# A change to a kernel

A Trainium2 kernel in Tile. Each change is traced through the code before it is run; then its result is given, and at the end why.

## The inputs

From the reference program:

~~~python
D_MODEL = 1024
BATCH = 1
SEQ = 2048
DEPTH = 1
DEC_BATCH = 1
DEC_SEQ = 1024
PAST_LEN = 128
CONV_WIDTH = 512
CONV_KERNEL = 31
N_HEADS = 4
HEAD_DIM = 64
V_DIM = 2 * HEAD_DIM
ATTN_WIDTH = N_HEADS * V_DIM
QK_WIDTH = N_HEADS * 2 * HEAD_DIM
ROPE_THETA = 10000.0
Q_BLOCK = 128
ALPHA = (2.0 * DEPTH) ** 0.25
BETA = (8.0 * DEPTH) ** -0.25
LN_EPS = 1e-5
SPLIT_SIZES = (CONV_WIDTH, CONV_WIDTH, CONV_WIDTH,
               QK_WIDTH, QK_WIDTH, ATTN_WIDTH,
               ATTN_WIDTH,
               D_MODEL, D_MODEL)
IN_WIDTH = sum(SPLIT_SIZES)
SPLIT_POINTS = tuple(int(v) for v in np.cumsum(SPLIT_SIZES)[:-1])
kernel_name = "hybrid_conformer_diffattn_encoder"
_first_inputs = setup_inputs
_narrow_inputs = setup_inputs
~~~

The reference program's inputs, by name, type and shape:

~~~text
x_prompt: float32 [1, 2048, 1024]
x_sample: float32 [1, 1024, 1024]
w_in: float32 [1, 1024, 5632]
b_in: float32 [1, 5632]
conv_dw: float32 [1, 31, 512]
conv_dw_b: float32 [1, 512]
conv_ln_g: float32 [1, 512]
conv_ln_b: float32 [1, 512]
w_conv_proj: float32 [1, 512, 1024]
b_conv_proj: float32 [1, 1024]
lam_q1: float32 [1, 64]
lam_k1: float32 [1, 64]
lam_q2: float32 [1, 64]
lam_k2: float32 [1, 64]
subln_g: float32 [1, 128]
w_attn_o: float32 [1, 512, 1024]
w_out: float32 [1, 1024, 1024]
b_out: float32 [1, 1024]
ln_g: float32 [1, 1024]
ln_b: float32 [1, 1024]
~~~

## The kernel

This version passes the check below.

~~~python
import math
from collections import defaultdict
from contextlib import ExitStack
import numpy as np
import concourse.bass as bass
import concourse.tile as tile
from concourse import mybir
from concourse._compat import with_exitstack
F32 = mybir.dt.float32
F32R = mybir.dt.float32r
AF = mybir.ActivationFunctionType
ALU = mybir.AluOpType
PSUM = bass.MemoryType.PSUM
DRAM = bass.MemoryType.DRAM
P = 128
DM = 1024
KT = DM // P
CW = 512
CT = CW // P
TAPS = 31
HALO = (TAPS - 1) // 2
NH = 4
HD = 64
TB = 1024
LENS = (2048, 1024)
LAM_INIT = 0.8 - 0.6 * math.exp(-0.3 * 0)
ALPHA = 2.0 ** 0.25
EPS = 1e-5
SCALE = 1.0 / math.sqrt(HD)
KAPPA = 2.0 ** -11
LAGS = (7, 5)
NE = 8
NST = NH * sum(LENS) // P
ROOT_MAX = 1.8446742e19
GLU_A, GLU_B, CGATE, Q, K, V, AGATE, MCONV, MATTN = 0, 2, 4, 6, 8, 10, 12, 14, 18
@with_exitstack
def encoder_kernel(ctx: ExitStack, tc: tile.TileContext, t: dict):
    nc = tc.nc
    const = ctx.enter_context(tc.tile_pool(name="const", bufs=1))
    dram = ctx.enter_context(tc.tile_pool(name="dram", bufs=1, space=DRAM))
    def cload(name, shape, src=None):
        s = const.tile(shape, F32, name=name)
        nc.scalar.dma_start(s, t[name] if src is None else src)
        return s
    bin_sb = cload("b_in_cols", [P, 44])
    dw_sb = cload("conv_dw", [P, CT, TAPS])
    cvec = cload("conv_vecs", [P, 3, CT])
    bcp = cload("b_conv_proj", [P, KT])
    subg = cload("subln_g", [P, 1])
    ident = cload("ident", [P, P])
    lamv = cload("lam", [P, 4, HD], bass.AP(
        tensor=t["lam"].tensor, offset=t["lam"].offset, ap=[[0, P], [HD, 4], [1, HD]]))
    ones_c = const.tile([P, P], F32, name="ones_c")
    nc.vector.memset(ones_c, 1.0 / CW)
    ones1 = const.tile([P, 1], F32, name="ones1")
    nc.vector.memset(ones1, 1.0)
    eps_t = const.tile([P, 1], F32, name="eps_t")
    nc.vector.memset(eps_t, EPS)
    zeros = const.tile([P, HALO], F32, name="zeros")
    nc.vector.memset(zeros, 0.0)
    lprod = const.tile([P, 2, HD], F32, name="lprod")
    nc.vector.tensor_mul(lprod, lamv[:, 0:4:2, :], lamv[:, 1:4:2, :])
    lsum = const.tile([P, 2], F32, name="lsum")
    nc.vector.reduce_sum(lsum, lprod, axis=mybir.AxisListType.X)
    nc.vector.tensor_scalar_min(lsum, lsum, 85.0)
    lexp = const.tile([P, 2], F32, name="lexp")
    nc.scalar.activation(lexp, lsum, AF.Exp)
    neglam = const.tile([P, 1], F32, name="neglam")
    nc.vector.tensor_sub(neglam, lexp[:, 1:2], lexp[:, 0:1])
    nc.vector.tensor_scalar_add(neglam, neglam, -LAM_INIT)
    nc.vector.tensor_scalar(neglam, neglam, 1e30, -1e30, op0=ALU.min, op1=ALU.max)
    lscale = const.tile([P, 1], F32, name="lscale")
    nc.vector.tensor_scalar(lscale, neglam, -1.0, 1.0, op0=ALU.mult, op1=ALU.max)
    nc.vector.tensor_max(lscale, lscale, neglam)
    nc.vector.reciprocal(lscale, lscale)
    kscale = const.tile([P, 1], F32, name="kscale")
    nc.vector.tensor_scalar_mul(kscale, lscale, KAPPA)
    thr = const.tile([P, 1], F32, name="thr")
    nc.vector.tensor_scalar_mul(thr, lscale, ROOT_MAX)
    nc.vector.tensor_mul(thr, thr, thr)
    epsl = const.tile([P, 1], F32, name="epsl")
    nc.vector.tensor_scalar_mul(epsl, lscale, math.sqrt(EPS))
    nc.vector.tensor_mul(epsl, epsl, epsl)
    nc.vector.tensor_scalar_max(epsl, epsl, 1e-35)
    gsub = const.tile([P, 1], F32, name="gsub")
    nc.vector.tensor_scalar_mul(gsub, subg, 1.0 - LAM_INIT)
    qd, kd, vd, sd, ud, cgd, agd, mcd, mad, ogd, ssqd, rrd = ([] for _ in range(12))
    for g, L in enumerate(LENS):
        qd.append([dram.tile([2, P, L], F32, name=f"qd{g}_{h}") for h in range(NH)])
        kd.append([dram.tile([2, P, L], F32, name=f"kd{g}_{h}") for h in range(NH)])
        vd.append(dram.tile([2, L // P, P, CW], F32, name=f"vd{g}"))
        sd.append([dram.tile([P, L], F32, name=f"sd{g}_{i}") for i in range(CT)])
        ud.append([dram.tile([P, L + 2 * HALO], F32, name=f"ud{g}_{i}") for i in range(CT)])
        cgd.append([dram.tile([P, L], F32, name=f"cgd{g}_{i}") for i in range(CT)])
        agd.append([dram.tile([P, L], F32, name=f"agd{g}_{i}") for i in range(CT)])
        mcd.append([dram.tile([P, L], F32, name=f"mcd{g}_{i}") for i in range(KT)])
        mad.append([dram.tile([P, L], F32, name=f"mad{g}_{i}") for i in range(KT)])
        ssqd.append(dram.tile([NH * L // P, P], F32, name=f"ssqd{g}"))
        rrd.append(dram.tile([NH, L], F32, name=f"rrd{g}"))
        ogd.append([dram.tile([P, L], F32, name=f"ogd{g}_{i}") for i in range(NH)])
    def split(pool, tag, src, shape, bufs, lo_engine=None):
        hi = pool.tile(shape, F32R, name=tag + "h", bufs=bufs)
        lo = pool.tile(shape, F32R, name=tag + "l", bufs=bufs)
        nc.scalar.activation(hi, src, AF.Copy)
        (lo_engine or nc.vector).tensor_sub(lo, src, hi.bitcast(F32))
        return hi, lo
    def mm3(ps, a, b, first, last):
        (ah, al), (bh, bl) = a, b
        nc.tensor.matmul(ps, ah, bh, start=first, stop=False)
        nc.tensor.matmul(ps, al, bh, start=False, stop=False)
        nc.tensor.matmul(ps, ah, bl, start=False, stop=last)
    with ExitStack() as st:
        pool = lambda **k: st.enter_context(tc.tile_pool(reuse_waits="tile", **k))
        xp = pool(name="a_x", bufs=9)
        evm = pool(name="a_evm", bufs=3)
        wp = pool(name="a_w", bufs=2)
        ld = pool(name="a_ld", bufs=4)
        cv = pool(name="a_cv", bufs=1)
        ev = pool(name="a_ev", bufs=5)
        psA = pool(name="a_ps", bufs=3, space=PSUM)
        psB = pool(name="a_ps2", bufs=2, space=PSUM)
        def load_raw(src):
            raw = ld.tile([P, TB], F32, name="raw")
            nc.sync.dma_start(raw, src)
            return raw
        def w_tiles():
            return [wp.tile([P, KT, 256], F32R, name=n) for n in ("wh", "wl")]
        def split_w(w, k0, k1, raw):
            hi, lo = (x[:, k0:k1] for x in w)
            raw = raw.rearrange("p (k f) -> p k f", f=256)
            nc.scalar.activation(hi, raw, AF.Copy)
            nc.gpsimd.tensor_sub(lo, raw, hi.bitcast(F32))
        def load_w(c):
            w = w_tiles()
            for i in (0, 4):
                split_w(w, i, i + 4, load_raw(t["w_in"][c, :, i:i + 4]))
            return w
        def conv_chunk(g, n):
            t0 = n * 512
            acc = cv.tile([P, CT, 512], F32, name="acc")
            for c0 in range(0, CT, 2):
                us = []
                for c in (c0, c0 + 1):
                    u = cv.tile([P, 512 + 2 * HALO], F32, name="uc", bufs=3)
                    nc.sync.dma_start(u, ud[g][c][:, t0:t0 + 512 + 2 * HALO])
                    us.append(u)
                for k in range(TAPS):
                    for c in (c0, c0 + 1):
                        src = us[c - c0][:, k:k + 512]
                        if k == 0:
                            nc.vector.tensor_scalar(acc[:, c], src, dw_sb[:, c, 0:1], cvec[:, 0, c:c + 1],
                                                    op0=ALU.mult, op1=ALU.add)
                        else:
                            nc.vector.scalar_tensor_tensor(acc[:, c], src, dw_sb[:, c, k:k + 1], acc[:, c],
                                                           op0=ALU.mult, op1=ALU.add)
                        yield
            tmp = lambda: cv.tile([P, 512], F32, name="cvtmp", bufs=4)
            sm, sm2 = tmp(), tmp()
            nc.gpsimd.tensor_add(sm, acc[:, 0], acc[:, 1])
            nc.gpsimd.tensor_add(sm2, acc[:, 2], acc[:, 3])
            nc.gpsimd.tensor_add(sm, sm, sm2)
            for _ in range(4):
                yield
            mean = psB.tile([P, 512], F32, name="psB")
            nc.tensor.matmul(mean, ones_c, sm, start=True, stop=True)
            for _ in range(3):
                yield
            for c in range(CT):
                nc.vector.tensor_sub(acc[:, c], acc[:, c], mean)
                yield
            for c in range(CT):
                s = cv.tile([P, 512], F32, name="cvsq", bufs=2)
                nc.scalar.activation(s, acc[:, c], AF.Square)
                if c:
                    nc.gpsimd.tensor_add(s, q2, s)
                q2 = s
                yield
            for _ in range(4):
                yield
            var = psB.tile([P, 512], F32, name="psB")
            nc.tensor.matmul(var, ones_c, q2, start=True, stop=True)
            sd_, rs = tmp(), tmp()
            nc.scalar.activation(sd_, var, AF.Sqrt, bias=eps_t)
            for _ in range(3):
                yield
            nc.vector.reciprocal(rs, sd_)
            for _ in range(5):
                yield
            for c in range(CT):
                nc.vector.tensor_mul(acc[:, c], acc[:, c], rs)
                sg = cv.tile([P, 512], F32, name="cvsq", bufs=2)
                nc.scalar.activation(sg, acc[:, c], AF.Sigmoid, bias=cvec[:, 2, c:c + 1], scale=cvec[:, 1, c:c + 1])
                nc.vector.tensor_scalar(acc[:, c], acc[:, c], cvec[:, 1, c:c + 1], cvec[:, 2, c:c + 1],
                                        op0=ALU.mult, op1=ALU.add)
                nc.gpsimd.tensor_mul(acc[:, c], acc[:, c], sg)
                nc.sync.dma_start(sd[g][c][:, t0:t0 + 512], acc[:, c])
                yield
        convs = []
        def pump(n):
            while n and convs:
                if next(convs[0], "end") == "end":
                    convs.pop(0)
                else:
                    n -= 1
        order = [GLU_B, GLU_A, GLU_B + 1, GLU_A + 1, K, CGATE, K + 1, CGATE + 1, Q, AGATE, Q + 1, AGATE + 1, V, V + 1]
        order += list(range(MCONV, MCONV + 4)) + list(range(MATTN, MATTN + 4))
        def etile():
            return ev.tile([P, TB], F32, name="ev")
        class Block:
            def __init__(self, bi):
                self.bi, (self.g, self.b) = bi, blocks[bi]
                self.xs, self.glub = [], {}
                g, L, p0 = self.g, LENS[self.g], self.b * TB
                self.cos, self.sin = (cv.tile([P, TB], F32, name=n) for n in ("cos", "sin"))
                nc.sync.dma_start(self.cos, t["cos"][:, p0:p0 + TB])
                nc.sync.dma_start(self.sin, t["sin"][:, p0:p0 + TB])
                if self.b == 0:
                    for c in range(CT):
                        nc.sync.dma_start(ud[g][c][:, 0:HALO], zeros)
                        nc.sync.dma_start(ud[g][c][:, HALO + L:], zeros)
        def evac(B, c, j, ps):
            g, f, t0 = B.g, 2 * c + j, B.b * TB
            bias = bin_sb[:, f:f + 1]
            if c in (GLU_B, GLU_B + 1):
                B.glub[j] = s = etile()
                nc.scalar.activation(s, ps, AF.Sigmoid, bias=bias)
            elif c in (GLU_A, GLU_A + 1):
                s = B.glub[j]
                nc.vector.scalar_tensor_tensor(s, ps, bias, s, op0=ALU.add, op1=ALU.mult)
                nc.sync.dma_start(ud[g][2 * (c - GLU_A) + j][:, HALO + t0:HALO + t0 + TB], s)
            elif c in (CGATE, CGATE + 1, AGATE, AGATE + 1):
                s = etile()
                nc.scalar.activation(s, ps, AF.Sigmoid, bias=bias)
                nc.vector.scalar_tensor_tensor(s, ps, bias, s, op0=ALU.add, op1=ALU.mult)
                dst, i = (cgd, 2 * (c - CGATE) + j) if c < AGATE else (agd, 2 * (c - AGATE) + j)
                nc.sync.dma_start(dst[g][i][:, t0:t0 + TB], s)
            elif c >= MCONV:
                s = evm.tile([P, TB], F32, name="evm")
                nc.scalar.activation(s, ps, AF.Sigmoid, bias=bias)
                dst, i = (mcd, 2 * (c - MCONV) + j) if c < MATTN else (mad, 2 * (c - MATTN) + j)
                nc.sync.dma_start(dst[g][i][:, t0:t0 + TB], s)
            else:
                h = 2 * (c - (Q if c < K else K)) + j
                q, sw, qc = etile(), etile(), etile()
                nc.scalar.activation(q, ps, AF.Identity, bias=bias)
                nc.vector.scalar_tensor_tensor(qc, ps, bias, B.cos, op0=ALU.add, op1=ALU.mult)
                for a in range(4):
                    d = a ^ 1
                    nc.sync.dma_start(sw[d * 32:(d + 1) * 32], q[a * 32:(a + 1) * 32])
                nc.gpsimd.tensor_mul(sw, sw, B.sin)
                nc.gpsimd.tensor_add(qc, qc, sw)
                nc.scalar.activation(sw.bitcast(F32R), qc, AF.Copy)
                nc.vector.tensor_sub(qc, qc, sw)
                dst = qd if c < K else kd
                nc.sync.dma_start(dst[g][h][0, :, t0:t0 + TB], sw)
                nc.sync.dma_start(dst[g][h][1, :, t0:t0 + TB], qc)
        def evac_v(B, c, t4, ps):
            o = (c - V) * 256
            vt, vh = etile(), etile()
            vt4, vh4 = (x.rearrange("p (t e) -> p t e", e=256) for x in (vt, vh))
            for i in range(4):
                nc.vector.tensor_add(vt4[:, i], ps[:, i * 256:(i + 1) * 256], bv[:, o:o + 256])
            nc.scalar.activation(vh.bitcast(F32R), vt, AF.Copy)
            nc.vector.tensor_sub(vt, vt, vh)
            for i, x in enumerate((vh4, vt4)):
                r = B.b * 8 + t4 * 4
                nc.sync.dma_start(vd[B.g][i, r:r + 4, :, o:o + 256].rearrange("t p e -> p t e"), x)
        def load_x(raw):
            hi = xp.tile([P, TB], F32R, name="xh")
            lo = xp.tile([P, TB], F32R, name="xl")
            nc.scalar.activation(hi, raw, AF.Copy)
            nc.vector.tensor_sub(lo, raw, hi.bitcast(F32))
            return hi, lo
        def mm(B, ps, w, j, k):
            for a, x in ((0, 0), (0, 1), (1, 0)):
                for n in range(2):
                    nc.tensor.matmul(ps[:, n * 512:(n + 1) * 512], w[a][:, k, j * P:(j + 1) * P],
                                     B.xs[k][x][:, n * 512:(n + 1) * 512],
                                     start=k == 0 and a == 0 and x == 0, stop=k == KT - 1 and a == 1)
        blocks = [(0, 0), (0, 1), (1, 0)]
        seq = [(bi, c) for bi in range(len(blocks)) for c in order]
        ws, xs = [w_tiles()], []
        for k in range(KT):
            if k % 4 == 0:
                raw = ld.tile([P, TB], F32, name="raw")
            part = raw[:, k % 4 * 256:(k % 4 + 1) * 256]
            nc.sync.dma_start(part, t["w_in"][order[0], :, k])
            split_w(ws[0], k, k + 1, part)
            xs.append(load_x(load_raw(t["xT"][0, :, k, :])))
        B = Block(0)
        B.xs = xs
        bv = cv.tile([P, CW], F32, name="bv")
        nc.sync.dma_start(bv, bass.AP(tensor=t["b_v"].tensor, offset=t["b_v"].offset, ap=[[0, P], [1, CW]]))
        for si, (bi, c) in enumerate(seq):
            w = ws.pop(0)
            last, first = c == order[-1], c == order[0]
            if si + 1 < len(seq):
                ws.append(load_w(seq[si + 1][1]))
            rate = 6 if bi == 0 else 11
            if c in (V, V + 1):
                for t4 in range(TB // P // 4):
                    ps = psA.tile([P, TB], F32, name="psA")
                    for tt in range(4):
                        tk = (t4 * 4 + tt) * P
                        for k in range(KT):
                            mm3(ps[:, tt * 256:(tt + 1) * 256], [x[:, tk:tk + P] for x in B.xs[k]],
                                [x[:, k] for x in w], k == 0, k == KT - 1)
                        pump(rate // 4)
                    evac_v(B, c, t4, ps)
            elif last or first:
                nxt = []
                raws = [load_raw(t["xT"][bi + 1, :, k, :]) for k in range(2)] if last and bi + 1 < len(blocks) else []
                pss = [psA.tile([P, TB], F32, name="psA") for _ in range(2)]
                for k in range(KT):
                    for j in range(2):
                        mm(B, pss[j], w, j, k)
                    if raws:
                        nxt.append(load_x(raws[k]))
                        if k + 2 < KT:
                            raws.append(load_raw(t["xT"][bi + 1, :, k + 2, :]))
                for j in range(2):
                    evac(B, c, j, pss[j])
                pump(2 * rate)
                if nxt:
                    B = Block(bi + 1)
                    B.xs = nxt
            else:
                for j in range(2):
                    ps = psA.tile([P, TB], F32, name="psA")
                    for k in range(KT):
                        mm(B, ps, w, j, k)
                    evac(B, c, j, ps)
                    pump(rate)
            if c == GLU_A + 1:
                todo = [0, 1] if B.g else ([0] if B.b == 0 else [1, 2, 3])
                convs += [conv_chunk(B.g, n) for n in todo]
        pump(10 ** 6)
    stats = const.tile([P, NST], F32, name="stats")
    col0 = [h * LENS[0] // P for h in range(NH)], [NH * LENS[0] // P + h * LENS[1] // P for h in range(NH)]
    def factors(g, pool, ps):
        n = NH * LENS[g] // P
        s0, s1, f = (pool.tile([NH * 16, P], F32, name=x, bufs=1)[:n] for x in ("ssq", "rs0", "fac"))
        nc.sync.dma_start(s0, ssqd[g])
        nc.tensor.transpose(ps[:n, :P], stats[:, col0[g][0]:col0[g][0] + n], ident)
        nc.vector.reciprocal(s1, ps[:n, :P])
        for _ in range(2):
            nc.vector.scalar_tensor_tensor(s0, s1, 1.0 / KAPPA, s0, op0=ALU.mult, op1=ALU.mult)
        nc.vector.tensor_scalar(f, s0, 1.0 / P, epsl[:n], op0=ALU.mult, op1=ALU.add)
        nc.vector.reciprocal(f, f)
        nc.vector.tensor_scalar(s0, s0, thr[:n], lscale[:n], op0=ALU.is_le, op1=ALU.mult)
        nc.vector.tensor_mul(s1, s1, s0)
        nc.scalar.activation(f, f, AF.Sqrt)
        nc.vector.tensor_mul(f, f, s1)
        nc.sync.dma_start(rrd[g].rearrange("h (t q) -> (h t) q", q=P), f)
    class Rows:
        def __init__(self, g, b):
            self.g, self.b, self.t0 = g, b, b * 512
            self.ins, self.gates, self.m, self.x, self.st = {"u": [], "o": []}, [], [], [], []
    def prepare(R, kind):
        g, r = R.g, slice(R.t0, R.t0 + 512)
        dst = R.ins[kind]
        loaded = []
        for i in range(CT + 2):
            if i >= 2:
                x1, x2, *rb = loaded.pop(0)
                if kind == "u":
                    nc.vector.tensor_mul(x1, x1, x2)
                else:
                    nc.vector.scalar_tensor_tensor(x1, x1, gsub, x2, op0=ALU.mult, op1=ALU.mult)
                    nc.vector.tensor_mul(x1, x1, rb[0])
                dst.append(split(cin if kind == "u" else mp, kind, x1, [P, 512], 4))
            if i < CT:
                src = [d[g][i][:, r] for d in {"u": (sd, cgd), "o": (ogd, agd)}[kind]]
                if kind == "o":
                    src.append(rrd[g][i, r].partition_broadcast(P))
                loaded.append([cin.tile([P, 512], F32, name=n, bufs=2) for n in ("x1", "x2", "rb")[:len(src)]])
                for x, y in zip(loaded[-1], src):
                    nc.sync.dma_start(x, y)
            yield
    rows = [Rows(g, b) for g, L in enumerate(LENS) for b in range(L // 512)]
    cin_stack = ExitStack()
    cw = ctx.enter_context(tc.tile_pool(name="c_w", bufs=1, reuse_waits="tile"))
    wres = {n: [cw.tile([P, CT, DM], F32R, name=n + x) for x in "hl"] for n in ("w_conv_proj", "w_attn_o")}
    with ExitStack() as st:
        pool = lambda **k: st.enter_context(tc.tile_pool(reuse_waits="tile", **k))
        sm = pool(name="b_sm", bufs=4)
        ap_ = pool(name="b_at", bufs=2)
        vp = pool(name="b_v", bufs=6)
        ep = pool(name="b_e", bufs=NE)
        kv_stack = ExitStack()
        kvp = kv_stack.enter_context(tc.tile_pool(name="b_kv", bufs=2, side="right", reuse_waits="tile"))
        psS = pool(name="b_s", bufs=2, space=PSUM)
        psT = pool(name="b_t", bufs=2, space=PSUM)
        psO = pool(name="b_o", bufs=2, space=PSUM)
        class Head:
            def __init__(self, g, h):
                self.km, self.vv = {}, {}
                for hf in range(LENS[g] // 1024):
                    r = slice(hf * 1024, (hf + 1) * 1024)
                    for c in range(2):
                        self.km[c, hf] = kk = kvp.tile([P, 1024], F32R, name="km", bufs=6)
                        for i in range(2):
                            nc.sync.dma_start(kk.bitcast(F32)[i * HD:(i + 1) * HD], kd[g][h][i, c * HD:(c + 1) * HD, r])
                for hf in range(LENS[g] // 1024):
                    for i in range(2):
                        self.vv[hf, i] = vx = vp.tile([P, 8, P], F32R, name="vv")
                        nc.sync.dma_start(vx.bitcast(F32), vd[g][i, hf * 8:hf * 8 + 8, :, h * P:(h + 1) * P]
                                          .rearrange("t p e -> p t e"))
        class Pair:
            def __init__(self, g, h, qp):
                self.g, self.h, self.qp, self.L = g, h, qp, LENS[g]
                self.steps, self.lag = self.L // 256, LAGS[g]
                self.at, self.e, self.mx = 10 ** 6, {}, {}
                self.col = col0[g][h] + 2 * qp
            def load(self, head):
                self.km, self.vv = head.km, head.vv
                self.qt = []
                for c in range(2):
                    for i in range(2):
                        qq = kvp.tile([P, 256], F32R, name=f"qq{c}{i}", bufs=2)
                        for r in range(2):
                            nc.sync.dma_start(qq.bitcast(F32)[r * HD:(r + 1) * HD, :],
                                              qd[self.g][self.h][i, c * HD:(c + 1) * HD, self.qp * 256:self.qp * 256 + 256])
                        self.qt.append(qq)
        def score(p, j, c, hf):
            if hf == 0:
                if c == 0 or p.L == 2048:
                    p.tile = ep.tile([P, 2048], F32, name="e")
                p.e[j, c] = p.tile[:, c * p.L % 2048:][:, :p.L]
                p.mx[j, c] = sm.tile([P, 2], F32, name="mx")
            mx = p.mx[j, c]
            s = psS.tile([P, 1024], F32, name="s")
            for n in range(2):
                for i in range(2):
                    nc.tensor.matmul(s[:, n * 512:(n + 1) * 512], p.qt[2 * c + i][:, j * P:(j + 1) * P],
                                     p.km[c, hf][:, n * 512:(n + 1) * 512], start=i == 0, stop=i == 1)
            nc.vector.tensor_scalar(p.e[j, c][:, hf * 1024:(hf + 1) * 1024], s, -SCALE,
                                    mx[:, hf - 1:hf] if hf else None, op0=ALU.mult, op1=ALU.min,
                                    accum_out=mx[:, hf:hf + 1])
        def soften(p, j, c):
            nh = p.L // 1024
            e = p.e[j, c]
            if c == 0:
                sc = stats[:, p.col + j:p.col + j + 1]
            else:
                sc = sm.tile([P, 1], F32, name="ssum")
            nc.scalar.activation(e, e, AF.Exp, bias=p.mx[j, c][:, nh - 1:nh], scale=-1.0, accum_out=sc)
            return sc
        def combine(p, j, sc):
            e, e0 = p.e[j, 1], p.e[j, 0]
            cc = sm.tile([P, 1], F32, name="cc")
            nc.vector.reciprocal(cc, sc)
            nc.gpsimd.tensor_mul(cc, cc, stats[:, p.col + j:p.col + j + 1])
            nc.gpsimd.tensor_scalar(e, e, cc, neglam, op0=ALU.mult, op1=ALU.mult)
            nc.gpsimd.tensor_add(e0, e0, e)
        def turn(p, kg):
            tp = psT.tile([P, 512], F32, name="tp").rearrange("p (a b) -> p a b", a=2)
            for i in range(2):
                for j in range(2):
                    kt = kg * 2 + i
                    nc.tensor.transpose(tp[:, i, j * P:(j + 1) * P], p.e[j, 0][:, kt * P:(kt + 1) * P], ident)
            ah = ap_.tile([P, 2, 256], F32R, name="ah")
            nc.scalar.activation(ah, tp, AF.Copy)
            return tp, ah
        def rest(tp, ah):
            al = ap_.tile([P, 2, 256], F32R, name="al")
            nc.vector.tensor_sub(al, tp, ah.bitcast(F32))
            return al
        def product(p, kg, ah, al):
            if kg == 0:
                p.ops = psO.tile([P, 512], F32, name="ops")
            for i in range(2):
                kt = kg * 2 + i
                mm3(p.ops[:, :256], (p.vv[kt // 8, 0][:, kt % 8], p.vv[kt // 8, 1][:, kt % 8]), (ah[:, i], al[:, i]), kt == 0, kt == p.L // P - 1)
        def squares(p):
            ot = sm.tile([P, 256], F32, name="ot", bufs=2)
            nc.scalar.activation(ot, p.ops[:, :256], AF.Copy)
            nc.sync.dma_start(ogd[p.g][p.h][:, p.qp * 256:p.qp * 256 + 256], ot)
            sq = sm.tile([P, 256], F32, name="sq", bufs=2)
            nc.scalar.activation(sq, ot, AF.Square, scale=kscale)
            return sq
        def sums(p, sq):
            row = sm.tile([1, 256], F32, name="row", bufs=1)
            nc.tensor.matmul(p.ops[0:1, 256:512], ones1, sq, start=True, stop=True)
            nc.scalar.activation(row, p.ops[0:1, 256:512], AF.Copy)
            c = p.col - col0[p.g][0]
            nc.sync.dma_start(ssqd[p.g][c:c + 2].rearrange("a b -> (a b)").unsqueeze(0), row)
        def resident():
            for n, (hi, lo) in wres.items():
                for k in range(CT):
                    raw = sm.tile([P, DM], F32, name="wraw", bufs=1)
                    nc.sync.dma_start(raw, t[n][:, k, :])
                    yield
                    nc.scalar.activation(hi[:, k], raw, AF.Copy)
                    nc.gpsimd.tensor_sub(lo[:, k], raw, hi[:, k].bitcast(F32))
        pairs = [Pair(g, h, qp) for g in range(2) for h in range(NH) for qp in range(LENS[g] // 256)]
        todo, ready = [], []
        for p in pairs:
            todo += [(p, j, c, hf) for j in range(2) for c in range(2) for hf in range(p.L // 1024)]
            ready += [(p, i) for i in range(p.steps)]
        eng = mybir.EngineType
        with tc.manual_schedule(engines={eng.PE, eng.DVE, eng.Activation, eng.Pool}):
            pieces = resident()
            cin = None
            now, kv, before, live = 0, {}, None, [0]
            kv[0, 0] = Head(0, 0)
            pairs[0].load(kv[0, 0])
            early, mid, late = defaultdict(list), defaultdict(list), defaultdict(list)
            while todo or ready or before or mid or late:
                now += 1
                for f in early.pop(now, ()):
                    f()
                if todo and (todo[0][3] or live[0] < NE):
                    p, j, c, hf = todo.pop(0)
                    live[0] += hf == 0 and (c == 0 or p.L == 2048)
                    if (j, c, hf) == (0, 0, 0):
                        nxt = pairs.index(p) + 1
                        if nxt < len(pairs):
                            x = pairs[nxt]
                            if (x.g, x.h) not in kv:
                                kv[x.g, x.h] = Head(x.g, x.h)
                            x.load(kv[x.g, x.h])
                    score(p, j, c, hf)
                    if (j, c, hf) == (1, 1, p.L // 1024 - 1):
                        p.at = now + p.lag
                    if hf == p.L // 1024 - 1:
                        def f(p=p, j=j, c=c, now=now):
                            sc = soften(p, j, c)
                            if c == 1:
                                def f():
                                    combine(p, j, sc)
                                    live[0] -= p.L == 2048
                                late[now + 2].append(f)
                        mid[now + 1].append(f)
                for again in range(2):
                    cur = None
                    if ready and ready[0][0].at + ready[0][1] <= now:
                        w, kg = ready.pop(0)
                        cur = w, kg, *turn(w, kg)
                        live[0] -= kg == w.steps - 1 and 2
                    if not again:
                        for f in mid.pop(now, ()):
                            f()
                    if before:
                        product(*before)
                        w, kg = before[:2]
                        if kg == w.steps - 1:
                            def f(w=w, now=now):
                                sq = squares(w)
                                late[now + 2].append(lambda: sums(w, sq))
                                if (w.g, w.h, w.qp) == (0, NH - 1, LENS[0] // 256 - 1):
                                    late[now + 6].append(lambda: factors(0, sm, psT.tile([P, 512], F32, name="tp")))
                            mid[now + 1].append(f)
                    before = cur and (cur[0], cur[1], cur[3], rest(*cur[2:]))
                    if not (ready and ready[0][0].at + ready[0][1] < now):
                        break
                for f in late.pop(now, ()):
                    f()
                if now % 16 == 0:
                    next(pieces, None)
                if not todo and cin is None:
                    kv_stack.close()
                    cin = cin_stack.enter_context(tc.tile_pool(name="c_in", bufs=2, side="right", reuse_waits="tile"))
                    for _ in prepare(rows[0], "u"):
                        pass
    with ExitStack() as st:
        pool = lambda **k: st.enter_context(tc.tile_pool(reuse_waits="tile", **k))
        bp = pool(name="c_b", bufs=1)
        io = pool(name="c_io", bufs=2)
        mp = pool(name="c_m", bufs=1)
        psY = pool(name="c_y", bufs=4, space=PSUM)
        psZ = pool(name="c_z", bufs=4, space=PSUM)
        def bload(name):
            s = bp.tile([P, DM], F32, name=name + "_b")
            nc.sync.dma_start(s, bass.AP(tensor=t[name].tensor, offset=t[name].offset, ap=[[0, P], [1, DM]]))
            return s
        def load_gates(R, f):
            r = slice(R.t0, R.t0 + 512)
            R.gates.append([io.tile([P, 512], F32, name=n, bufs=3) for n in ("mc", "ma")])
            for x, d in zip(R.gates[-1], (mcd, mad)):
                nc.sync.dma_start(x, d[R.g][f][:, r])
        def merge(R, meanwhile):
            for f in range(KT):
                if f + 2 < KT:
                    load_gates(R, f + 2)
                y = []
                for n, src in (("w_conv_proj", R.ins["u"]), ("w_attn_o", R.ins["o"])):
                    y.append(psY.tile([P, 512], F32, name="y"))
                    for k in range(CT):
                        mm3(y[-1], [w[:, k, f * P:(f + 1) * P] for w in wres[n]], src[k], k == 0, k == CT - 1)
                mc, ma = R.gates[f]
                nc.vector.scalar_tensor_tensor(mc, y[0], bcp[:, f:f + 1], mc, op0=ALU.add, op1=ALU.mult)
                nc.vector.tensor_mul(ma, y[1], ma)
                nc.gpsimd.tensor_add(mc, mc, ma)
                R.m.append(split(mp, "m", mc, [P, 512], KT))
                if meanwhile:
                    meanwhile.pop(0)()
                if f >= 4:
                    load_residual(R, f - 4)
        def load_residual(R, tt):
            r0 = (0 if R.g == 0 else LENS[0]) + R.t0 + tt * P
            R.x.append(io.tile([P, DM], F32, name="xr", bufs=4))
            nc.sync.dma_start(R.x[tt], t["x"][r0:r0 + P, :])
        def residual(R, tt):
            nc.vector.scalar_tensor_tensor(R.x[tt], R.x[tt], ALPHA, bo, op0=ALU.mult, op1=ALU.add)
            R.st.append(io.tile([P, 2, 6], F32, name="bst", bufs=4))
        def finish(R, tt):
            x, mv = R.x[tt], io.tile([P, 4], F32, name="mv", bufs=4)
            nc.vector.bn_aggr(mv[:, 0:2], R.st[tt])
            nc.vector.scalar_tensor_tensor(x, x, mv[:, 0:1], lg, op0=ALU.subtract, op1=ALU.mult)
            nc.scalar.activation(mv[:, 2:3], mv[:, 1:2], AF.Sqrt, bias=eps_t)
            nc.vector.reciprocal(mv[:, 3:4], mv[:, 2:3])
            nc.vector.scalar_tensor_tensor(x, x, mv[:, 3:4], lb, op0=ALU.mult, op1=ALU.add)
            nc.sync.dma_start(t["y"][R.g][R.t0 + tt * P:R.t0 + (tt + 1) * P, :], x)
        def add(R, n, tt, z):
            c = slice(n * 512, (n + 1) * 512)
            nc.vector.tensor_add(R.x[tt][:, c], R.x[tt][:, c], z)
            nc.vector.bn_stats(R.st[tt][:, n], R.x[tt][:, c])
        def w_piece(n, k, pool, tag, bufs, raw="zraw"):
            raw = cin.tile([P, 512], F32, name=raw, bufs=2)
            nc.sync.dma_start(raw, t["w_out"][:, k, n * 512:(n + 1) * 512])
            return split(pool, tag, raw, [P, 512], bufs, nc.gpsimd)
        order = [(n, k) for _ in rows for n in range(2) for k in range(KT)][:-KT]
        coming = []
        def next_piece():
            if order:
                coming.append(w_piece(*order.pop(0), io, "z", 3))
        def project(R, n, meanwhile):
            zs = [psZ.tile([P, 512], F32, name="z") for _ in range(4)]
            for k in range(KT):
                w = coming.pop(0)
                for tt in range(4):
                    mm3(zs[tt], [m[:, tt * P:(tt + 1) * P] for m in R.m[k]], w, k == 0, k == KT - 1)
                next_piece()
                for f in meanwhile[k:k + 1]:
                    f()
            for tt in range(4):
                add(R, n, tt, zs[tt])
        last = []
        def last_piece():
            k = len(last)
            last.append(w_piece(1, k, (cin, mp)[k // 4], "uo"[k // 4], 4, "x1"))
        def project_last(R):
            for tt in range(4):
                z = psZ.tile([P, 512], F32, name="z")
                for k in range(KT):
                    mm3(z, [m[:, tt * P:(tt + 1) * P] for m in R.m[k]], last[k], k == 0, k == KT - 1)
                add(R, 1, tt, z)
                finish(R, tt)
        for _ in prepare(rows[0], "o"):
            pass
        for f in range(2):
            load_gates(rows[0], f)
        for _ in range(3):
            next_piece()
        bo, lg, lb = bload("b_out"), bload("ln_g"), bload("ln_b")
        meanwhile = []
        for R, nxt in zip(rows, rows[1:] + [None]):
            merge(R, meanwhile)
            if R is rows[0]:
                factors(1, io, psY.tile([P, 512], F32, name="y"))
            steps = {kind: [lambda i=i: next(i)] * (CT + 2) if nxt else [] for kind in "uo"
                     for i in [nxt and prepare(nxt, kind)]}
            both = lambda *fs: lambda: [f() for f in fs]
            first = steps["u"] + [lambda: None] * (KT - len(steps["u"])) if nxt else [last_piece] * KT
            project(R, 0, [both(f, *([lambda tt=k - 4: residual(R, tt)] if k >= 4 else [])) for k, f in enumerate(first)])
            if nxt:
                project(R, 1, steps["o"] + [lambda f=f: load_gates(nxt, f) for f in range(2)])
                meanwhile = [lambda R=R, tt=tt: finish(R, tt) for tt in range(4)]
            else:
                project_last(R)
        cin_stack.close()
def _rope_tables():
    pos = np.arange(2048, dtype=np.float32)
    inv = (np.float32(1.0) / np.power(np.float32(10000.0), np.arange(0, HD, 2, dtype=np.float32) / np.float32(HD)))
    ang = (pos[None, :] * inv.astype(np.float32)[:, None]).astype(np.float32)
    c, s = np.cos(ang), np.sin(ang)
    cos = np.concatenate([c, c, c, c], axis=0)
    sin = np.concatenate([-s, s, -s, s], axis=0)
    return np.ascontiguousarray(cos, np.float32), np.ascontiguousarray(sin, np.float32)
def kernel(x_prompt, x_sample, w_in, b_in, conv_dw, conv_dw_b, conv_ln_g, conv_ln_b, w_conv_proj, b_conv_proj,
           lam_q1, lam_k1, lam_q2, lam_k2, subln_g, w_attn_o, w_out, b_out, ln_g, ln_b):
    import concourse.bacc as _bacc
    from concourse.bass_utils import run_bass_kernel_spmd as _run
    f = lambda a: np.ascontiguousarray(np.asarray(a))
    x = np.concatenate([f(x_prompt)[0], f(x_sample)[0]], axis=0)
    cos, sin = _rope_tables()
    cols = lambda v: v.reshape(-1, P).T
    host = {
        "xT": x.reshape(3, TB, KT, P).transpose(0, 3, 2, 1),
        "x": x,
        "w_in": f(w_in)[0].reshape(KT, P, 22, 256).transpose(2, 1, 0, 3),
        "b_in_cols": cols(f(b_in)[0]),
        "b_v": f(b_in)[0][2560:3072].reshape(1, CW),
        "conv_dw": f(conv_dw)[0].T.reshape(CT, P, TAPS).transpose(1, 0, 2),
        "conv_vecs": np.stack([cols(f(v)[0]) for v in (conv_dw_b, conv_ln_g, conv_ln_b)], axis=1),
        "w_conv_proj": f(w_conv_proj)[0].reshape(CT, P, DM).transpose(1, 0, 2),
        "b_conv_proj": cols(f(b_conv_proj)[0]),
        "lam": np.concatenate([f(lam_q1), f(lam_k1), f(lam_q2), f(lam_k2)], axis=0).reshape(1, 4, HD),
        "subln_g": f(subln_g)[0].reshape(P, 1),
        "w_attn_o": f(w_attn_o)[0].reshape(NH, P, DM).transpose(1, 0, 2),
        "w_out": f(w_out)[0].reshape(KT, P, DM).transpose(1, 0, 2),
        "b_out": f(b_out), "ln_g": f(ln_g), "ln_b": f(ln_b),
        "cos": cos, "sin": sin, "ident": np.eye(P, dtype=np.float32),
    }
    nc = _bacc.Bacc("TRN2", target_bir_lowering=False, num_devices=1)
    arrays, t = {}, {}
    for name, a in host.items():
        a = np.ascontiguousarray(a)
        arrays["in_" + name] = a
        t[name] = nc.dram_tensor("in_" + name, a.shape, mybir.dt.from_np(a.dtype), kind="ExternalInput").ap()
    t["y"] = [nc.dram_tensor(f"out_{g}", (L, DM), F32, kind="ExternalOutput").ap() for g, L in enumerate(LENS)]
    with tile.TileContext(nc, schedule_with_timeline_sim=True) as tc:
        encoder_kernel(tc, t)
    r = _run(nc, [arrays], core_ids=[0])
    return tuple(r.results[0][f"out_{g}"].reshape(1, L, DM) for g, L in enumerate(LENS))
~~~

## The check

Each version is built for the chip and then run in the instruction-level simulator with its race detector on. The run must end, and the outputs must be finite and agree with the reference within bounds. A version can fail by a data race, a semaphore race, a deadlock, NaN or inf, wrong values, a read of memory that it has not written, or a refusal by the build. The simulator fills memory that was never written with NaN and refuses most reads of bytes that still belong to an earlier tile. Tile gives a tile its slot at its first write; tiles of one tag take their slots in the order in which the code first writes them, while other ready work may be reordered; a deadlock over slots is found when the kernel is built.

## Change 1, to the kernel above

~~~diff
--- before.py
+++ after.py
@@ -28,7 +28,7 @@
 EPS = 1e-5
 SCALE = 1.0 / math.sqrt(HD)
 KAPPA = 2.0 ** -11
-LAGS = (7, 5)
+LAGS = (9, 7)
 NE = 8
 NST = NH * sum(LENS) // P
 ROOT_MAX = 1.8446742e19
@@ -50,10 +50,10 @@
     ident = cload("ident", [P, P])
     lamv = cload("lam", [P, 4, HD], bass.AP(
         tensor=t["lam"].tensor, offset=t["lam"].offset, ap=[[0, P], [HD, 4], [1, HD]]))
-    ones_c = const.tile([P, P], F32, name="ones_c")
-    nc.vector.memset(ones_c, 1.0 / CW)
-    ones1 = const.tile([P, 1], F32, name="ones1")
-    nc.vector.memset(ones1, 1.0)
+    ones_c = const.tile([P, P], F32R, name="ones_c")
+    nc.vector.memset(ones_c.bitcast(F32), 1.0 / CW)
+    ones1 = const.tile([P, 2], F32R, name="ones1")
+    nc.vector.memset(ones1.bitcast(F32), 1.0)
     eps_t = const.tile([P, 1], F32, name="eps_t")
     nc.vector.memset(eps_t, EPS)
     zeros = const.tile([P, HALO], F32, name="zeros")
@@ -135,6 +135,11 @@
             for i in (0, 4):
                 split_w(w, i, i + 4, load_raw(t["w_in"][c, :, i:i + 4]))
             return w
+        def total(x):
+            ps = psB.tile([P, 512], F32, name="psB")
+            for i, part in enumerate(split(cv, "tt", x, [P, 512], 1, nc.gpsimd)):
+                nc.tensor.matmul(ps, ones_c, part, start=i == 0, stop=i == 1)
+            return ps
         def conv_chunk(g, n):
             t0 = n * 512
             acc = cv.tile([P, CT, 512], F32, name="acc")
@@ -161,8 +166,7 @@
             nc.gpsimd.tensor_add(sm, sm, sm2)
             for _ in range(4):
                 yield
-            mean = psB.tile([P, 512], F32, name="psB")
-            nc.tensor.matmul(mean, ones_c, sm, start=True, stop=True)
+            mean = total(sm)
             for _ in range(3):
                 yield
             for c in range(CT):
@@ -177,8 +181,7 @@
                 yield
             for _ in range(4):
                 yield
-            var = psB.tile([P, 512], F32, name="psB")
-            nc.tensor.matmul(var, ones_c, q2, start=True, stop=True)
+            var = total(q2)
             sd_, rs = tmp(), tmp()
             nc.scalar.activation(sd_, var, AF.Sqrt, bias=eps_t)
             for _ in range(3):
@@ -478,21 +481,23 @@
             nc.sync.dma_start(ogd[p.g][p.h][:, p.qp * 256:p.qp * 256 + 256], ot)
             sq = sm.tile([P, 256], F32, name="sq", bufs=2)
             nc.scalar.activation(sq, ot, AF.Square, scale=kscale)
-            return sq
+            return split(sm, "sq", sq, [P, 256], 1, nc.gpsimd)
         def sums(p, sq):
             row = sm.tile([1, 256], F32, name="row", bufs=1)
-            nc.tensor.matmul(p.ops[0:1, 256:512], ones1, sq, start=True, stop=True)
+            for i in range(2):
+                nc.tensor.matmul(p.ops[0:1, 256:512], ones1[:, :1], sq[i], start=i == 0, stop=i == 1)
             nc.scalar.activation(row, p.ops[0:1, 256:512], AF.Copy)
             c = p.col - col0[p.g][0]
             nc.sync.dma_start(ssqd[p.g][c:c + 2].rearrange("a b -> (a b)").unsqueeze(0), row)
         def resident():
             for n, (hi, lo) in wres.items():
                 for k in range(CT):
-                    raw = sm.tile([P, DM], F32, name="wraw", bufs=1)
-                    nc.sync.dma_start(raw, t[n][:, k, :])
-                    yield
-                    nc.scalar.activation(hi[:, k], raw, AF.Copy)
-                    nc.gpsimd.tensor_sub(lo[:, k], raw, hi[:, k].bitcast(F32))
+                    for c in (slice(0, 512), slice(512, 1024)):
+                        raw = sm.tile([P, 512], F32, name="wraw", bufs=1)
+                        nc.sync.dma_start(raw, t[n][:, k, c])
+                        yield
+                        nc.scalar.activation(hi[:, k, c], raw, AF.Copy)
+                        nc.gpsimd.tensor_sub(lo[:, k, c], raw, hi[:, k, c].bitcast(F32))
         pairs = [Pair(g, h, qp) for g in range(2) for h in range(NH) for qp in range(LENS[g] // 256)]
         todo, ready = [], []
         for p in pairs:
@@ -547,7 +552,7 @@
                         if kg == w.steps - 1:
                             def f(w=w, now=now):
                                 sq = squares(w)
-                                late[now + 2].append(lambda: sums(w, sq))
+                                late[now + 3].append(lambda: sums(w, sq))
                                 if (w.g, w.h, w.qp) == (0, NH - 1, LENS[0] // 256 - 1):
                                     late[now + 6].append(lambda: factors(0, sm, psT.tile([P, 512], F32, name="tp")))
                             mid[now + 1].append(f)
@@ -556,7 +561,7 @@
                         break
                 for f in late.pop(now, ()):
                     f()
-                if now % 16 == 0:
+                if now % 8 == 0:
                     next(pieces, None)
                 if not todo and cin is None:
                     kv_stack.close()
~~~

### Trace

1. The diff, hunk by hunk.
 - `LAGS` goes from (7, 5) to (9, 7): `p.at`, and so when `turn`, `product` and `sums` are emitted.
 - `ones_c` becomes F32R. `ones1` becomes [P, 2] F32R. Both memsets go through an F32 view.
 - `total(x)` is new: tags `tth`, `ttl` in `cv` (bufs 1), and a `psB` tile.
 - `mean` and `var` come from `total`.
 - `squares` returns a split: tags `sqh`, `sql` in `sm` (bufs 1). `sums` runs two matmuls into `p.ops[0:1, 256:512]`.
 - `resident` works in halves: `wraw` is [P, 512], with 16 pieces instead of 8.
 - `sums` moves from `late[now + 2]` to `late[now + 3]`; `pieces` is stepped every 8 trips.

2. Constants. The memsets write F32 views of the tiles, every byte, before any read. 1/512 and 1.0 are powers of two, so the F32R form loses nothing. Both operands of each new matmul are F32R. `ones1[:, :1]` and `p.ops[0:1, 256:512]` agree on M=1, N=256. This closes.

3. `total`. `split` writes `tth` on ScalarE and `ttl` on GpSimd, from SBUF `x`; GpSimd touches no PSUM. Two matmuls follow at once, start on the first and stop on the second, in a bank of their own. A second `total` reuses `tth` after the first's matmuls, which are already emitted. Phase A is not under `manual_schedule`. No cycle appears here.

4. Space. Phase A gains 2 x 2048 bytes. Roughly: xp 72, evm 12, wp 32, ld 16, cv 40.5, ev 20, constants about 4 KiB, near 197 KiB against about 208. Phase B gains `sqh`+`sql` = 2048 bytes and loses 4096 - 2048 = 2048 in `wraw`: a net of zero. Only padding on `ones1` could differ. This closes.

5. `resident`. Each half is loaded, then after a `yield` split from the same `raw`; slices `c` cover 0:512 and 512:1024. Sixteen pieces need 17 `next` calls at every eighth trip, so about 136 trips; the 32 long pairs alone take 256. The weights are complete. This closes.

6. Does `LAGS` overrun the 8 `e` slots? Let a long pair's last score be at T. Its turns run T+9..T+16 (steps = 8). Tiles open at T-7, T-5, T-3, T-1; combines come at T-2 and T+2 (`late[now + 2]` uses the score's own `now`); the last two go at T+16. In steady state the count reaches 8 at most, and the gate `live[0] < NE` is never met on a long pair. The gate only delays emission. No fault here by itself.

7. PSUM in phase B: `psS` takes 2 x 2 banks, `psT` 2, `psO` 2, making 8. `psO` has two slots of tag `ops`. A third pair's `ops` must wait until the first one's last accessor is done, and that accessor is in `sums` (matmul and ScalarE copy on `p.ops`). PE order is the written order under `manual_schedule`. Question: is `sums(p)` always emitted before the first `product` two pairs later? With long pairs, two pairs later is many trips later, so yes there. The risk lies where the `again` loop emits two steps per trip, at the change from L=2048 to L=1024.

8. Scores at that change, with trip 0 as the last score of the last long pair p. `p.at` = 9. Live is 5 after trip 0 (p-1 holds 2, p holds 3).
 - q1 (short, 4 scores) runs at trips 1-4; live goes 6, then 5 by p's combine at 2, then 6 at trip 3. `q1.at` = 4 + 7 = 11.
 - q2 opens tiles at trips 5 (live 7) and 7 (live 8). Its last score at trip 8 meets `todo[0][3]` = 0 and live = 8, so it waits. The turn of (p-1, 7) in trip 8 drops live to 6. The score comes at trip 9, so `q2.at` = 16.

9. Turns and products. `ready` is in pair order, so q1 stands behind p until trip 16.
 - Trip 16, again 0: `turn(p,7)`, `product(p,6)`. Then (q1,0) has 11 < 16, so the loop repeats. Again 1: `turn(q1,0)`, `product(p,7)`. This is p's last product, so `mid[17]` gets f with `now` = 16.
 - Trip 17: `turn(q1,1)`; the mid runs `squares(p)` and books `late[16 + 3]` = `late[19]`; `product(q1,0)` takes the second `ops` slot. Since 13 < 17, again: `turn(q1,2)`, `product(q1,1)`.
 - Trip 18: `turn(q1,3)`, `product(q1,2)`. (q2,0) has 16 < 18, so again: `turn(q2,0)`, `product(q1,3)`.
 - Trip 19, again 0: `turn(q2,1)` (17 <= 19), then `product(q2,0)`. Here `kg == 0` makes a new `ops` and writes it. Only at the end of trip 19 does `late.pop(19)` emit `sums(p)`.

10. Test against slots. Live `ops` at `product(q2,0)` are p's (its `sums` not yet emitted) and q1's (its `squares` was emitted in trip 19's mids, its `sums` are due at 21). Both slots are held. The matmul of `product(q2,0)` waits for a release of p's `ops`, which needs `matmul(p.ops[0:1, 256:512], ...)`. That matmul stands later on the same PE order. PE cannot pass its own waiting instruction, so the wait is circular. With the old `late[now + 2]`, `sums(p)` would fall in trip 18, ahead of `product(q2,0)`; the move by one trip is what puts it behind.

11. Does any line loosen this? `q2.at` could be 15, 16 or 17 and (q2,0) would still be turned in the second pass of trip 18, so the gate's exact trip does not matter. The second half of the bank is part of the same tile `ops`, so it is no separate slot. `manual_schedule` names PE, so the matmuls are not moved. The cycle stands.

12. `sqh`/`sql` with bufs 1. In trip 19 the mid emits `squares(q1)`, which rewrites `sqh` ahead of the emission of `sums(p)` in `late`. ScalarE would then wait on a PE matmul emitted later. That adds a dependence on the same stuck matmul, and is no unordered access: Tile orders the tile's reuse.

13. Weighing. Numerics, operands and space close. The one fault is certain in emission order: the third `ops` tile is first written before `sums` of the first is emitted, with two slots and a fixed PE order. A slot deadlock is found at build, before any value is computed. The forecast is a deadlock.

Verdict before the run: it deadlocks (chance of passing: 4 in 100).

### Result

The version deadlocked.

~~~text
DeadlockException: Deadlock detected!
Tile km_18563 (needed by I-18564, InstDMACopy from kernel.py::406) is waiting for a slot of tag 'km' (without tag= or offset=, a tile's tag is its name) of pool 'b_kv' (bufs=6); all of that tag's slots are held by km_16750, km_16753, km_17478, km_17481, km_18021, km_18024.
Tile qq00_17647 (needed by I-17648, InstDMACopy from kernel.py::425) is waiting for a slot of tag 'qq00' (without tag= or offset=, a tile's tag is its name) of pool 'b_kv' (bufs=2); all of that tag's slots are held by qq00_17245, qq00_17488.
Tile qq01_17650 (needed by I-17651, InstDMACopy from kernel.py::425) is waiting for a slot of tag 'qq01' (without tag= or offset=, a tile's tag is its name) of pool 'b_kv' (bufs=2); all of that tag's slots are held by qq01_17248, qq01_17491.
Tile qq10_17653 (needed by I-17654, InstDMACopy from kernel.py::425) is waiting for a slot of tag 'qq10' (without tag= or offset=, a tile's tag is its name) of pool 'b_kv' (bufs=2); all of that tag's slots are held by qq10_17251, qq10_17494.
Tile qq11_17656 (needed by I-17657, InstDMACopy from kernel.py::425) is waiting for a slot of tag 'qq11' (without tag= or offset=, a tile's tag is its name) of pool 'b_kv' (bufs=2); all of that tag's slots are held by qq11_17254, qq11_17497.
Tile vv_18569 (needed by I-18570, InstDMACopy from kernel.py::410) is waiting for a slot of tag 'vv' (without tag= or offset=, a tile's tag is its name) of pool 'b_v' (bufs=6); all of that tag's slots are held by vv_16756, vv_16758, vv_17484, vv_17486, vv_18027, vv_18029.
Tile ops_17564 (needed by I-17565, InstMatmult from kernel.py::109) is waiting for a slot of tag 'ops' (without tag= or offset=, a tile's tag is its name) of pool 'b_o' (bufs=2); all of that tag's slots are held by ops_17283, ops_17454.
[cut]
~~~

## Trying a fix

Step 10 found it: `ops_17564` fits q2's third `ops`, stopped at its first matmul in `mm3`. The holders `ops_17283` and `ops_17454` then fit p and q1. The `km`, `qq` and `vv` waits likely follow. `sums` must return to `now + 2`, before `product(q2,0)`.

~~~diff
--- before.py
+++ after.py
@@ -553,5 +553,5 @@
                             def f(w=w, now=now):
                                 sq = squares(w)
-                                late[now + 3].append(lambda: sums(w, sq))
+                                late[now + 2].append(lambda: sums(w, sq))
                                 if (w.g, w.h, w.qp) == (0, NH - 1, LENS[0] // 256 - 1):
                                     late[now + 6].append(lambda: factors(0, sm, psT.tile([P, 512], F32, name="tp")))
~~~

`sums(p)` now ends trip 18, before trip 19's `product(q2,0)` and `squares(q1)`, so `ops` and the single `sqh`/`sql` slots free in order. Doubled trips keep a short pair's last product in the second pass, so each later third pair starts three trips on. Long pairs leave more room. PSUM and SBUF totals do not change. What remains is a fault hidden behind the deadlock, such as the one-column F32R matmul. Chance of passing: 88 in 100.

The patched version passed the check.

The run confirms that the order with `now + 2` builds and gives outputs within bounds, with the new `LAGS` and the F32R sums in place; the patched version was not run on a chip. The patch cures the fault. It gives up only the change's extra trip between `squares` and `sums`. No run tested another hunk alone, and which pair each printed `ops` id belongs to remains a reading of the emission order. One sentence before the run was false: doubled trips do not keep every short pair's last product in the second pass. The gate on `live[0]` holds the last score of the third short pair until trip 17, so its turns start at trip 24; q2's last product falls in the single pass of trip 21, with its `sums` in trip 23, and the third short pair's first product comes in trip 25, seven trips after q1's last. Later short pairs take one step per trip, and each `sums` still comes before the first product two pairs later.

## Why change 1 failed

The deciding rule comes from Tile's slots together with `tc.manual_schedule`, which fixes the order on PE: on an engine whose order is fixed, a write that needs a slot must not be emitted before an instruction of the same engine that the slot's release waits for.

Before the change, `late[now + 2]` protected these lines. Even with two steps per trip, it emitted a pair's `sums` before the first `product` two pairs later.

On a chip. The build stops while the instructions are being ordered, so no program exists and nothing reaches a chip.

The trace in hindsight. Steps 7 to 10 decided it, and they hold.

Step 6 is loose: "the count reaches 8 at most"; recounted, the steady peak is 7, met at T-3 and T-1. Its conclusion, that the gate never blocks a long pair, holds.

Step 12's dependence, `squares(q1)` in trip 19 ahead of `sums(p)`, is absent from the patched version, where `sums(p)` falls in trip 18. Whether it would deadlock alone was not run. The pass also agrees with what steps 2 to 5 found on operands and space.

To carry over. When a hand-ordered pipeline delays the last use of a tile by a trip, recount the emission order at the change to shorter work items, where two steps are emitted per trip: with `bufs=2` and the second tile still holding its slot, the first tile's uses on an engine of fixed order must be emitted before that engine's first write of the third tile, and its uses on other engines must not wait for anything that this engine emits after that write.
